# A change to a kernel

A Trainium2 kernel in raw Bass. Each change is traced through the code before it is run; then its result is given, and at the end why.

## The inputs

From the reference program:

~~~python
D_MODEL = 1024
BATCH = 1
SEQ = 256
DEPTH = 1
GRID_W = 64
CTX_LEN = 256
DA_HEADS = 4
DA_HEAD_DIM = 64
DA_V_DIM = 2 * DA_HEAD_DIM
DA_WIDTH = DA_HEADS * DA_V_DIM
HG_HEADS = 4
HG_HEAD_DIM = 128
HG_WIDTH = HG_HEADS * HG_HEAD_DIM
MIX_WIDTH = DA_WIDTH + HG_WIDTH
IN_WIDTH = 3 * DA_WIDTH + 5 * HG_WIDTH
SPLITS = (DA_WIDTH, 2 * DA_WIDTH, 3 * DA_WIDTH, 3 * DA_WIDTH + HG_WIDTH,
          3 * DA_WIDTH + 2 * HG_WIDTH, 3 * DA_WIDTH + 3 * HG_WIDTH, 3 * DA_WIDTH + 4 * HG_WIDTH)
CTX_KV_END = 3 * DA_WIDTH + 3 * HG_WIDTH
CTX_SPLITS = (DA_WIDTH, 2 * DA_WIDTH, 2 * DA_WIDTH + HG_WIDTH, 2 * DA_WIDTH + 2 * HG_WIDTH)
CHUNK = 64
Q_BLOCK = 128
N_EXPERTS = 16
CAPACITY_FACTOR = 2
EXPERT_FF = 1024
ROPE_THETA = 10000.0
NORM_EPS = 1e-6
DEPTH_2 = 2
N_MIXERS = 2
MLA_HEADS = 8
QK_NOPE = 128
QK_ROPE = 64
V_DIM = 128
Q_LORA = 256
KV_LORA = 128
MLA_WIDTH = MLA_HEADS * V_DIM
MLA_IN_WIDTH = Q_LORA + KV_LORA + QK_ROPE + MLA_WIDTH
ROPE_AXIS_DIM = QK_ROPE // 2
def setup_inputs(seed=0):
    out = dict(first_inputs(seed))
    for name, value in second_inputs(seed + 1).items():
        if name != "x":
            out[name + "_2"] = value
    return out
def setup_inputs(seed=0):
    import zlib
    import numpy as np
    out = dict(_drawn_inputs(seed))
    spreads = {}
    factors = {'norm_post_ffn': 3.835,
     'da_lambda_k2': 3.493,
     'ctx_2': 5.718,
     'norm_g_2': 8.0,
     'b_ada_2': 4.955,
     'mla_g_qa_2': 8.0,
     'mla_w_qup_2': 2.975,
     'mla_g_kva_2': 8.0,
     'final_g_2': 2.882}
    for name, (base, spread) in spreads.items():
        noise = np.random.default_rng([zlib.crc32(name.encode()), seed]).standard_normal(out[name].shape)
        drawn = base * np.exp(spread * noise) if base else spread * noise
        out[name] = jnp.asarray(drawn.astype(out[name].dtype))
    for name, factor in factors.items():
        out[name] = (out[name] * factor).astype(out[name].dtype)
    return out
~~~

## The kernel

This version passes the check below. Parts that the changes do not touch are left out, as marked.

~~~python
from contextlib import ExitStack
import numpy as np
import concourse.bass as bass
from concourse import mybir
ALU = mybir.AluOpType
ACT = mybir.ActivationFunctionType
F32 = mybir.dt.float32
U8 = mybir.dt.uint8
AX = mybir.AxisListType.X
P = 128
D = 1024
J = D // P
T = 256
TB = T // P
TN = 512
# ... lines 16 to 22 left out
MH = 8
# ... lines 24 to 56 left out
def fourier_constants():
    t = np.arange(T)
    a = 2 * np.pi * ((t[:, None] * t[None, :]) % T) / T
    cs = np.concatenate([np.cos(a)[:, 0:P + 1], np.sin(a)[:, 1:P]], 1) / np.sqrt(T)
# ... lines 61 to 70 left out
    out.append(np.eye(P, dtype=bool))
# ... lines 72 to 88 left out
LATE_MODS = [18, 19, 20, 21]
GATE_MODS = [4, 5, 10, 11, 16, 17, 22, 23]
LATER_GATES = GATE_MODS[5:]
class Steps:
    def __init__(self, eng, own, reached):
        self.eng, self.own, self.reached, self.last = eng, own, reached, None
    def did(self, ins, sem=None):
# ... lines 96 to 98 left out
        self.last = (s, self.reached[s.name])
    def settle(self):
        self.eng.wait_ge(*self.last)
def block_program(nc, a, out):
    ctx = ExitStack()
    with ctx:
        sems = {}
        def sem(name):
            if name not in sems:
                sems[name] = ctx.enter_context(nc.semaphore(name))
            return sems[name]
# ... lines 110 to 145 left out
        freed = [sem(f"freed{b}") for b in range(8)]
# ... lines 147 to 149 left out
        def claim(name, b):
            turns[name] = (b, used[b])
            used[b] += 1
        def pe_take(pe, name):
            b, n = turns[name]
            if n:
                pe.wait_ge(freed[b], n)
            return bank[b]
        def wait_filled(eng, name):
            b, n = turns[name]
            eng.wait_ge(filled[b], n + 1)
            return bank[b]
        def wait_copied(eng, name):
            b, n = turns[name]
            eng.wait_ge(freed[b], n + 1)
        def fills(ins, name):
            ins.then_inc(filled[turns[name][0]], 1)
        def frees(steps, ins, name):
            b, n = turns[name]
            ins.then_inc(freed[b], 1)
            steps.last = (freed[b], n + 1)
# ... lines 171 to 250 left out
        def wait_tile(pe, name, j=J, n=TN):
# ... lines 252 to 267 left out
        xr3 = xres[:, :].rearrange("p (b d) -> p b d", b=TB)
# ... lines 269 to 280 left out
        ssq = small[:, 0:8]
        rr = small[:, 8:16]
# ... lines 283 to 421 left out
        exp_base = list(used)
# ... lines 423 to 426 left out
                claim(("f", b, n), 4 + 2 * b + n)
        def late_claims():
# ... lines 429 to 438 stand in the diff
                claim(("g2", m), m)
            claim(("cqT",), 6)
# ... lines 441 to 444 left out
            for m in range(MH // 2):
# ... lines 446 to 448 left out
            for m in range(MH // 2):
                claim(("kn", m), (6, 7, 0, 1)[m])
            for b in range(TB):
                for g in range(2):
                    claim(("v2", b, g), (2, 3, 6, 7)[2 * b + g])
            claim(("late_columns",), 7)
            for n in range(MH * TB):
                claim(("s2", n), n % 4)
            for n in range(MH * TB):
# ... lines 458 to 461 left out
            for b in range(TB):
                for n in range(2):
                    claim(("y2", b, n), 2 * b + n)
# ... lines 465 to 470 left out
            for m in range(MH // 2):
# ... lines 472 to 476 left out
            for b in range(TB):
                for n in range(2):
                    claim(("y3", b, n), 2 * b + n)
# ... lines 480 to 485 left out
        G = [hT[:, i * D:(i + 1) * D] for i in range(4)]
        post_norm = (state, state1)
        c2 = ctxb[:, :].rearrange("p (b d) -> p b d", b=TB)
        uT = scr[:, 6144:8192].rearrange("p (j t) -> p j t", j=J)
# ... lines 490 to 492 left out
        xn = tmpb[:, :].rearrange("p (b d) -> p b d", b=TB)
        h2T = kT[:, :].rearrange("p (j t) -> p j t", j=J)
        router = qh[:, 0:J * 32].rearrange("p (j e) -> p j e", j=J)
        router4 = qh[:, 0:J * 32].rearrange("p (h j e) -> p h j e", h=2, j=4)[:, :, :, 0:E]
# ... lines 497 to 508 left out
        xin_cur = ilat[:, 0:256].rearrange("p (j c) -> p j c", j=J)
# ... lines 510 to 519 left out
        u2T = kT[:, :].rearrange("p (j t) -> p j t", j=J)
# ... lines 521 to 527 left out
        knT = ring[:, (SLOTS - 1) * SLOT:].rearrange("p (h t) -> p h t", h=MH)
        v2 = gates[:, 0:4096].rearrange("p (b n) -> p b n", b=2 * TB)
        qnT = ctxb[:, :].rearrange("p (h t) -> p h t", h=MH)
        qrope = vda[:, 0:1024]
        gT = tmpb[:, :].rearrange("p (h t) -> p h t", h=MH)
        oT = kT[:, :].rearrange("p (h t) -> p h t", h=MH)
# ... lines 534 to 538 left out
        gT3 = gates[:, 0:2048].rearrange("p (h t) -> p h t", h=MH)
        oT3 = gates[:, 2048:4096].rearrange("p (h t) -> p h t", h=MH)
# ... lines 541 to 549 left out
        JH = J // 2
        def expert_src(w, e, half):
            return w[bass.ds(e, 1), half * TN:(half + 1) * TN, :].rearrange("e (p j) n -> p (e j n)", p=P)
        def expert_view(s):
            return slot_view(s, JH, D)
        def expert_slot(s):
            return ring[:, s * SLOT:(s + 1) * SLOT]
        extra = [(0, 0, JH, gates[:, 0:JH * D]), (1, 0, 2, vda[:, :]), (1, 2, JH, kT[:, :]), (2, 0, 2, ctxb)]
# ... lines 558 to 564 left out
        def _(sp):
            sp.dma_start(rows, a["rows"]).then_inc(sem("rows_in"), 16)
            sp.dma_start(xr3, a["x"][0].rearrange("(b p) d -> p b d", p=P)).then_inc(sem("x_in"), 16)
# ... lines 568 to 587 left out
            def extra_tile(k):
                s, j0, j1, dst = extra[k]
                w, half = expert_tiles[s]
                sp.dma_start(dst, expert_src(w, 1, half)[:, j0 * D:j1 * D]).then_inc(sem(f"extra{s}"), 16)
            def expert_tile(e, s, j0=0):
# ... lines 593 to 595 left out
                sp.dma_start(expert_slot(s)[:, j0 * D:], expert_src(w, e, half)[:, j0 * D:]).then_inc(landed[s], 16)
# ... lines 597 to 623 left out
            for name, src, s in late:
# ... lines 625 to 627 left out
                elif held[s][0] == "ada":
                    sp.wait_ge(sem("late_mod"), LATE_MODS.index(held[s][1]) + 1)
# ... lines 630 to 633 left out
            for b in range(TB):
                sp.wait_ge(sem("result"), b + 1)
                sp.dma_start(out[0].rearrange("(b p) d -> p b d", p=P)[:, b, :], xr3[:, b, :])\
# ... lines 637 to 639 left out
        def _(pool):
            roots = [0]
            rooted = {}
            def root_inverse(c0, n, signal, parts=None, eps=None):
                roots[0] += 1
                for name, value in rooted.get("last", ()):
                    pool.wait_ge(sem(name), value)
                rooted[signal] = rooted.get(signal, 0) + 1
                rooted["last"] = ((signal, rooted[signal]),)
                pool.wait_ge(sem("mean_square"), roots[0])
                if eps is not None:
                    pool.tensor_tensor(meps[:, 0:n], ssq[:, c0:c0 + n], eps, ALU.add).then_inc(sem("mean_eps"), 1)
                elif parts is None:
                    pool.tensor_scalar(meps[:, 0:n], ssq[:, c0:c0 + n], EPS, None, ALU.add)\
                        .then_inc(sem("mean_eps"), 1)
                else:
                    pool.tensor_scalar(meps[:, 0:n], ssq[:, parts:parts + 1], ssq[:, parts + 1:parts + 2], EPS,
                                       ALU.add, ALU.add).then_inc(sem("mean_eps"), 1)
                pool.wait_ge(sem("mean_eps"), roots[0])
                pool.tensor_tensor(rr[:, c0:c0 + n], meps[:, 0:n], powers[:, 0:n], ALU.pow).then_inc(sem(signal), 1)
# ... lines 660 to 681 left out
            for i, row in enumerate((a["b_ada"][0, 2 * D:3 * D], a["b_ada"][0, 5 * D:6 * D],
                                     a["b_ada_2"][0, 2 * D:3 * D], a["b_ada_2"][1, 2 * D:3 * D])):
                pool.dma_start(G[i], row.partition_broadcast(P)).then_inc(sem("post_in"), 16)
# ... lines 685 to 687 left out
            pool.memset(qh[:, 0:J * 32], 0.0).then_inc(sem("router_set"), 1)
# ... lines 689 to 697 left out
            for b in range(TB):
                root_inverse(b, 1, "rstd_y", 2 * b)
# ... lines 700 to 711 left out
                                   ALU.mult).then_inc(sem("operands"), 1)
            for b in range(TB):
# ... lines 714 to 720 stand in the diff
            pool.dma_start(fgrow, a["final_g_2"].partition_broadcast(P)).then_inc(sem("fg_in"), 16)
            for k in range(2):
# ... lines 723 to 725 left out
        def _(pe):
            def sum_of(o, terms, start=True, stop=True):
                for i, (l, r) in enumerate(terms):
                    ins = pe.matmul(o, l, r, start=start and i == 0, stop=stop and i == len(terms) - 1)
                return ins
# ... lines 731 to 778 left out
            def heads_out(name, w, hs, rhs, n):
                o = pe_take(pe, name)
                for i, h in enumerate(hs):
                    ins = sum_of(o[:, i * n:(i + 1) * n], [(w[:, j, h * P:(h + 1) * P], rhs[j]) for j in range(J)])
                fills(ins, name)
            def tokens_out(name, w, x, b, n=TN, n0=0):
                o = pe_take(pe, name)
                fills(sum_of(o[:, 0:n], [(x[:, j, b * P:(b + 1) * P], w[:, j, n0:n0 + n]) for j in range(J)]), name)
            lat = [hT3[:, j, 0:T] for j in range(J)]
            def first_gate(h, half):
                o = pe_take(pe, ("z", 0, h)) if half == 0 else bank[turns[("z", 0, h)][0]]
                ins = sum_of(o[:, 0:T], [(w3[:, j, h * P:(h + 1) * P], lat[j])
# ... lines 791 to 822 left out
            for d in range(2):
                pe.wait_ge(sem("lfc_ready"), d + 1)
                tri = C(("after", "before")[d])
                for b in range(TB):
# ... lines 827 to 830 left out
                    fills(sum_of(o[:, :], terms), ("dsum", d, b))
# ... lines 832 to 944 left out
            def context_latent(b):
                w = wait_tile(pe, ("kvctx",), J, KVL + ROPE)
# ... lines 947 to 972 left out
            def heads_product(b, n, g, start, stop):
                o = pe_take(pe, ("y", b, n)) if start else bank[turns[("y", b, n)][0]]
                w = wait_tile(pe, ("out", n))
                ins = sum_of(o[:, :], [(mixT[g][:, jj, b * P:(b + 1) * P], w[:, 4 * g + jj, :]) for jj in range(4)],
# ... lines 977 to 994 left out
            for b in range(TB):
                pe.wait_ge(sem("x1_normed"), b + 1)
                for g in range(2):
                    turn_chunks(("x1T", b, g), xn[:, b, :], g, True)
# ... lines 999 to 1036 left out
            def gather(x):
                for b in range(TB):
                    for g in range(2):
                        ins = pe.matmul(bank[2][32 * g:32 * g + 32, :], x[:, b, :], xn[:, b, g * TN:(g + 1) * TN],
# ... lines 1041 to 1054 left out
            for s, j0, j1, x in extra:
                w1[s][j0:j1] = [x[:, j * D:(j + 1) * D] for j in range(j1 - j0)]
            def gate_up(e, n_done):
                pe.wait_ge(sem("xin_ready"), n_done + 1)
                pe.wait_ge(freed[0], n_done + exp_base[0])
                for half in range(2):
# ... lines 1061 to 1065 left out
                    for j in range(half * JH, half * JH + JH):
                        for t in range(4):
# ... lines 1068 to 1070 left out
                            ins = pe.matmul(bank[0][32 * t:32 * t + 32, :], xin_cur[:, j, :], x[:, n0:n0 + TN],
                                            start=j == 0, stop=j == J - 1)
                    ins.then_inc(filled[0] if half else gate_up_half, 1)
            def down(e, last=False):
                pe.wait_ge(freed[0], e + (exp_base[0] + 1))
                pe.wait_ge(sem("scatter_ready"), e + 1)
                pe.wait_ge(freed[1], e + exp_base[1])
# ... lines 1078 to 1080 left out
                pe.wait_ge(freed[1], e + (exp_base[1] + 1))
                if not last:
                    pe.wait_ge(sem("rows_ready"), e + 2)
                for n in range(2):
                    pe.wait_ge(freed[2 + n], e + exp_base[2 + n])
                for c in range(2):
# ... lines 1087 to 1090 left out
                                            w[4 + c][:, q, n * TN:(n + 1) * TN], start=c == 0, stop=c == 1)
                        if c:
                            ins.then_inc(filled[2 + n], 1)
# ... lines 1094 to 1103 stand in the diff
                            fills(ins, ("f", b, n))
                if not last:
                    ins.then_inc(sem("scattered"), 1)
            def next_gather(e):
                pe.wait_ge(sem("operands"), e + 1)
                pe.wait_ge(freed[2], e + exp_base[2])
                gather(onehot_cur)
            def next_operands(e):
                pe.wait_ge(sem("rows_ready"), e + 2)
                pe.wait_ge(freed[1], e + (exp_base[1] + 1))
# ... lines 1114 to 1116 left out
            for k in (1, 2):
                pe.wait_ge(freed[k], exp_base[k])
# ... lines 1119 to 1143 left out
            down(E - 1, last=True)
            scatter(E - 1, last=True)
            wkv = wait_tile(pe, ("kvup",), 1, MH * (NOPE + KVL))
# ... lines 1147 to 1154 left out
            def values_out(b, g):
                o = pe_take(pe, ("v2", b, g))
                fills(pe.matmul(o[:, :], ckv_all[:, b * P:(b + 1) * P], wvh[:, 4 * g:4 * g + 4, P:2 * P],
# ... lines 1158 to 1166 stand in the diff
                    turn_chunks((tag, b, g), xn[:, b, :], g)
            def block_turned(tag, b):
# ... lines 1169 to 1182 stand in the diff
                heads_out(("g2", m), w, (2 * (m % 2), 2 * (m % 2) + 1), lat2, T)
            mla_gate(0)
            mla_gate(1)
# ... lines 1186 to 1199 left out
            wq = wait_tile(pe, ("qup",), 2, MH * (NOPE + ROPE))
# ... lines 1201 to 1203 left out
            for k in range(2):
                o = pe_take(pe, ("qr", k))
                for i in range(4):
                    ins = sum_of(o[64 * (i % 2):64 * (i % 2) + 64, (i // 2) * T:(i // 2 + 1) * T],
# ... lines 1208 to 1211 left out
            def queries_out(m):
                o = pe_take(pe, ("qn", m))
                for i in range(2):
                    h = 2 * m + i
                    ins = sum_of(o[:, i * T:(i + 1) * T],
# ... lines 1217 to 1227 left out
            for m in range(MH // 2):
                keys_out("kn", m, ckv_all[:, 0:T])
            for b in range(TB):
                for g in range(2):
                    values_out(b, g)
            for m in range(MH // 2):
                wait_copied(pe, ("qn", m))
            def mla_scores(k):
                m, b = divmod(k, TB)
                if b == 0:
                    wait_copied(pe, ("knc", m))
# ... lines 1239 to 1245 left out
                for i in range(2):
                    ps = slice(64 * i, 64 * i + 64)
                    fills(pe.matmul(o[i][:, :], qrope[ps, m * T + b * P:m * T + (b + 1) * P], kp_all[ps, :],
                                    start=False, stop=True), ("s2", 2 * k + i))
            n_pairs = MH * TB // 2
            mla_scores(0)
            mla_scores(1)
            pe.wait_ge(sem("late_mod"), len(LATE_MODS))
            o = pe_take(pe, ("late_columns",))
            for k in range(len(LATE_MODS)):
# ... lines 1256 to 1260 left out
            for b in range(2 * TB):
                for g in range(2):
                    wait_copied(pe, ("v2", b, g))
            for k in range(n_pairs):
# ... lines 1265 to 1274 left out
                if b == TB - 1:
                    for i in range(2):
# ... lines 1277 to 1280 left out
                        fills(sum_of(o[:, 0:T], [(v2[:, q, h * P:(h + 1) * P], pTs[h % 4][:, q, :])
                                                 for q in range(4)]), ("o2", h))
            for h in range(MH):
                wait_copied(pe, ("o2", h))
            for b in range(TB):
                for n in range(2):
                    if (b, n) == (1, 1):
                        turn_block("x3T", 0, "x3_normed")
                    tokens_out(("y2", b, n), wait_tile(pe, ("mout", n)), oT, b)
            block_turned("x3T", 0)
            wf = [wait_tile(pe, ("fin", n)) for n in range(2)]
            tokens_out(("fz", 0, 0), wf[0], u2T, 0)
            turn_block("x3T", 1, "x3_normed")
            tokens_out(("fz", 0, 1), wf[1], u2T, 0)
            block_turned("x3T", 1)
            for n in range(2):
                tokens_out(("fz", 1, n), wf[n], u2T, 1)
            for m in range(MH // 2):
# ... lines 1299 to 1314 left out
            for m in range(4):
                o = pe_take(pe, ("fa", m))
                for i in range(2):
                    g = 2 * m + i
                    ins = sum_of(o[:, i * T:(i + 1) * T], [(z3[:, b, g * P:(g + 1) * P], fft[:, b * T:(b + 1) * T])
# ... lines 1320 to 1324 left out
            for b in range(TB):
                for n in range(2):
                    w = wait_tile(pe, ("fout", n))
                    o = pe_take(pe, ("y3", b, n))
                    for j in range(J):
                        if (b, n) == (0, 0) and j % 2 == 0:
                            pe.wait_ge(sem("mixed"), j // 2 + 1)
                        ins = pe.matmul(o[:, :], oT3[:, j, b * P:(b + 1) * P], w[:, j, :],
                                        start=j == 0, stop=j == J - 1)
                    fills(ins, ("y3", b, n))
        @block.scalar
        def _(act):
# ... lines 1337 to 1344 stand in the diff
            st.settle()
            def input_norm(s, x, name):
                act.wait_ge(sem(name), 16)
                for b in range(TB):
                    square(x[:, b, :], 2 * s + b, D, b == TB - 1)
# ... lines 1350 to 1357 left out
            input_norm(0, xr3, "x_in")
# ... lines 1359 to 1454 left out
            for b in range(2 * TB):
                o = wait_filled(act, ("v", b))
                frees(st, act.activation(v3[:, b, :], o[:, :], ACT.Copy), ("v", b))
                if b == 1:
                    act.wait_ge(sem("ctx2_in"), 16)
                    for i in range(TB):
                        square(c2[:, i, :], i, D, i == TB - 1)
# ... lines 1462 to 1465 left out
            def da_exp(n):
# ... lines 1467 to 1470 left out
                for i in range(2):
                    o = bank[turns[("s", b, h, i)][0]]
                    c = 2 * (n % 2) + i
                    frees(st, act.activation(pbuf[c], o[:, :], ACT.Exp, bias=mx[:, c:c + 1], scale=DH ** -0.5,
                                             accum_out=da_sums[:, 8 * i + n:8 * i + n + 1]), ("s", b, h, i))
# ... lines 1476 to 1481 left out
            for b in range(TB):
# ... lines 1483 to 1486 left out
                for h in range(HEADS):
                    square(o[:, h * P:(h + 1) * P], 4 * b + h, P, (b, h) == (TB - 1, HEADS - 1))
# ... lines 1489 to 1499 left out
            for n, (b, h) in enumerate(da):
# ... lines 1501 to 1504 left out
                if h == HEADS - 1:
# ... lines 1506 to 1510 left out
                    for i in range(HEADS):
                        square(o[:, i * P:(i + 1) * P], 4 * b + i, P, i == HEADS - 1)
# ... lines 1513 to 1519 left out
            for b in range(TB):
                take_mix(b, 0)
# ... lines 1522 to 1531 stand in the diff
                residual_norm(0, b)
            turned_modulated(("x1T",), h2T, FFN, bs=[0])
            for b in range(TB):
                o = wait_filled(act, ("kvc", b))
                square(o[:, 0:KVL], b, KVL, b == TB - 1)
            turned_modulated(("x1T",), h2T, FFN, bs=[1])
            act.wait_ge(sem("rstd_kvc"), 1)
            for b in range(TB):
                o = bank[turns[("kvc", b)][0]]
                st.did(act.activation(kvn[:, b, :], o[:, 0:KVL], ACT.Copy, scale=rr[:, b:b + 1]))
# ... lines 1542 to 1544 left out
            for b in range(TB):
                act.wait_ge(sem("logit_max"), b + 1)
                frees(st, act.activation(aff[:, b, :], bank[turns[("logit", b)][0]][:, 0:E], ACT.Exp,
                                         bias=mx[:, b:b + 1], accum_out=rs[:, b:b + 1]), ("logit", b))
# ... lines 1549 to 1551 left out
            def gate_exp(e):
                act.wait_ge(filled[0], e + (exp_base[0] + 1))
                act.activation(eg, bank[0][0:64, :], ACT.Silu).then_inc(sem("gate_silu"), 1)
            def hidden_turned(e):
                act.wait_ge(filled[1], e + (exp_base[1] + 1))
                act.activation(hmT, bank[1][:, :].rearrange("p (j n) -> p j n", j=4)[:, :, 0:64], ACT.Copy)\
                   .then_inc(freed[1], 1)
            def down_out(e):
                act.wait_ge(filled[2], e + (exp_base[2] + 1))
                act.activation(yb[0], bank[2][:, :], ACT.Copy).then_inc(freed[2], 1)
# ... lines 1562 to 1575 left out
            def take_keys(name, m, t0):
                o = wait_filled(act, (name, m))
                frees(st, act.activation(knT[:, 2 * m:2 * m + 2, t0:t0 + T],
# ... lines 1579 to 1597 stand in the diff
            for k in range(2):
                o = wait_filled(act, ("qr", k))
                frees(st, act.activation(qraw[:, k * TN:(k + 1) * TN], o[:, :], ACT.Copy), ("qr", k))
            for m in range(MH // 2):
                o = wait_filled(act, ("qn", m))
                frees(st, act.activation(ctxb[:, m * TN:(m + 1) * TN], o[:, :], ACT.Copy), ("qn", m))
            for m in range(MH // 2):
                take_keys("kn", m, 0)
            for b in range(TB):
                for g in range(2):
                    o = wait_filled(act, ("v2", b, g))
                    if g == 0:
                        frees(st, act.activation(v2[:, b, 0:TN], o[:, :], ACT.Copy), ("v2", b, g))
            def mla_exp(k):
                act.wait_ge(sem("mla_max"), k + 1)
                c = 2 * (k % 2)
                for i in range(2):
                    n = 2 * k + i
                    frees(st, act.activation(p2[n % 4], bank[turns[("s2", n)][0]][:, :], ACT.Exp,
                                             bias=mx[:, c + i:c + i + 1], scale=(NOPE + ROPE) ** -0.5,
                                             accum_out=rs[:, n % 4:n % 4 + 1]), ("s2", n))
            mla_exp(0)
            mla_exp(1)
            for k in range(MH * TB // 2):
# ... lines 1622 to 1630 left out
                if k + 2 < MH * TB // 2:
                    mla_exp(k + 2)
            for b in range(TB):
                residual_norm(2, b)
                turned_modulated(("x3T",), u2T, FNO, bs=[b])
# ... lines 1636 to 1638 left out
            for m in range(MH // 2):
# ... lines 1640 to 1650 left out
            for b in range(TB):
                residual_norm(3, b)
        @block.vector
        def _(dve):
            st = Steps(dve, sem("dve_step"), reached)
            def step(ins, signal=None):
                st.did(ins, sem(signal) if signal else None)
            def sigmoid_in_place(x, steps=2):
                step(dve.tensor_scalar(x, x, 1.0, None, ALU.add))
# ... lines 1660 to 1672 left out
            for l in range(2):
                for i in range(2):
                    c0 = (2 * l + i) * J
                    ins = dve.tensor_tensor(act_cols[l][:, :, i:i + 1].rearrange("p j m -> p (j m)"),
                                            cols[:, c0:c0 + J], ecol[:, c0:c0 + J], ALU.mult)
                    step(ins, "silu_c") if (l, i) == (1, 1) else step(ins)
            def input_norm(s):
                dve.wait_ge(sem("rstd_in"), s + 1)
                for b in range(TB):
                    c = 2 * s + b
                    step(dve.tensor_scalar((tm3, cx3)[s][:, b, :], (xr3, cx3)[s][:, b, :], rr[:, c:c + 1], None,
                                           ALU.mult), "normed")
            def turned_modulated(tag, dst, s, t0=0, bs=range(TB)):
                for b in bs:
                    name = tag + (b, 1)
                    o = wait_filled(dve, name)
                    for j in range(4, 8):
                        ins = dve.tensor_scalar(dst[:, j, t0 + b * P:t0 + (b + 1) * P],
                                                o[:, (j - 4) * P:(j - 3) * P], mc[:, s, 1, j:j + 1],
                                                mc[:, s, 0, j:j + 1], ALU.mult, ALU.add)
# ... lines 1693 to 1699 left out
            def mod_columns(i):
# ... lines 1701 to 1704 left out
                for r, s in enumerate(sets):
                    c0 = (2 * s + k) * J + 4 * half
                    ins = dve.tensor_tensor(modc[:, c0:c0 + 4], v[:, :, r:r + 1].rearrange("p j r -> p (j r)"),
                                            biasc[:, 4 * i:4 * i + 4], ALU.add)
                    frees(st, ins, ("modT", i)) if r == len(sets) - 1 else step(ins)
            def fold(s, norm, signal, js=slice(0, J)):
                st.settle()
                step(dve.scalar_tensor_tensor(mc[:, s, 1, js], mc[:, s, 1, js], 1.0, norm[:, js], ALU.add, ALU.mult),
                     signal)
                st.settle()
            for half in range(2):
                js = slice(4 * half, 4 * half + 4)
# ... lines 1717 to 1857 left out
            step(dve.tensor_tensor(level_sides(len(LEVELS))[0], kg[0], kg[1], ALU.add), "x_ready")
# ... lines 1859 to 1870 left out
            for s, x in enumerate((q3, k3)):
# ... lines 1872 to 1878 left out
                step(dve.tensor_tensor(x[:, :, 0:T], x[:, :, 0:T], rtmp.rearrange("p (a t) -> p a t", a=HEADS),
                                       ALU.add), "roped")
# ... lines 1881 to 1894 left out
            for b in range(TB):
                g_ = gb[:, b * TN:(b + 1) * TN]
                dve.wait_ge(sem("gb_tanh"), b + 1)
                frees(st, dve.scalar_tensor_tensor(g_, g_, 1.0, bank[turns[("g", b)][0]][:, :], ALU.add, ALU.mult),
# ... lines 1899 to 1904 left out
            for b in range(TB):
                step(dve.tensor_scalar(c2[:, b, :], c2[:, b, :], rr[:, b:b + 1], None, ALU.mult), "c2_normed")
            def recurrent_out():
                dve.wait_ge(sem("rstd_oh"), 1)
                for b in range(TB):
                    o = wait_filled(dve, ("oh", b))
                    for h in range(HEADS):
                        ins = dve.scalar_tensor_tensor(mix[:, b, TN + h * P:TN + (h + 1) * P],
                                                       o[:, h * P:(h + 1) * P], rr[:, 4 * b + h:4 * b + h + 1],
# ... lines 1914 to 1927 left out
            def gate_rows(n):
# ... lines 1929 to 1932 left out
                cs = slice(half * TN, (half + 1) * TN)
                frees(st, dve.tensor_tensor(G[i][:, cs], o[:, :], G[i][:, cs], ALU.add), ("gt", GATE_MODS[n]))
                if i < 2:
                    st.settle()
                    step(dve.tensor_tensor(G[i][:, cs], G[i][:, cs], post_norm[i][:, cs], ALU.mult))
            def da_difference(n):
# ... lines 1939 to 1947 left out
                step(dve.scalar_tensor_tensor(pbuf[c], pbuf[c + 1], cf[:, c + 1:c + 2], pbuf[c], ALU.mult, ALU.add),
# ... lines 1949 to 1957 left out
            for n, (b, h) in enumerate(da):
# ... lines 1959 to 1966 left out
                if h == HEADS - 1:
                    dve.wait_ge(sem("rstd_o"), b + 1)
                    o = bank[turns[("o", b)][0]]
                    for i in range(HEADS):
                        ins = dve.scalar_tensor_tensor(mix[:, b, i * P:(i + 1) * P], o[:, i * P:(i + 1) * P],
                                                       rr[:, 4 * b + i:4 * b + i + 1], subln[:, :], ALU.mult, ALU.mult)
                        frees(st, ins, ("o", b)) if i == HEADS - 1 else step(ins)
# ... lines 1974 to 1998 stand in the diff
            frees(st, dve.tensor_copy(logit_parts, o[:, 0:T]), ("logits",))
            for b in range(TB):
# ... lines 2001 to 2022 left out
            step(dve.tensor_tensor_scan(work, affT, affT, 0.0, ALU.add, ALU.max))
# ... lines 2024 to 2038 left out
            def tokens_out(e, turned):
# ... lines 2040 to 2046 left out
                dve.tensor_tensor(x, x, mod[0], ALU.add).then_inc(sem("xin_ready"), 1)
# ... lines 2048 to 2057 left out
            def hidden_product(e):
                dve.wait_ge(sem("gate_silu"), e + 1)
                dve.tensor_tensor(hm, eg, bank[0][64:P, :], ALU.mult).then_inc(freed[0], 1)
            def down_out(e):
                dve.wait_ge(filled[3], e + (exp_base[3] + 1))
                dve.tensor_copy(yb[1], bank[3][:, :]).then_inc(freed[3], 1)
# ... lines 2064 to 2068 left out
                hidden_product(e)
                rows_out(e + 1)
                down_out(e)
# ... lines 2072 to 2086 stand in the diff
                step(dve.tensor_scalar(cqn[:, b, :], o[:, 0:QL], rr[:, b:b + 1], None, ALU.mult))
                step(dve.tensor_scalar(kvl[:, b, :], o[:, QL:QL + KVL], rr[:, 2 + b:3 + b], None, ALU.mult))
                frees(st, dve.tensor_copy(kpl[:, b, :].rearrange("p (a n) -> p a n", a=2),
                                          o[:, QL + KVL:448].rearrange("p (a n) -> p a n", a=1)
                                          .broadcast_to([P, 2, ROPE])), ("pa", b))
            st.settle()
            step(dve.memset(cf[:, 8:9], 0.0), "lat_normed")
            def late_product(k):
                name = ("ada", LATE_MODS[k])
                s = slot_of[name]
                dve.wait_ge(landed[s], 16 * (turn_of[name] + 1))
                w, total, col = slot_view(s, J, TN), late_sums[k], act_cols[1]
                step(dve.tensor_scalar(total, w[:, 0, :], col[:, 0, 0:1], None, ALU.mult))
                for j in range(1, J):
                    st.settle()
# ... lines 2102 to 2108 stand in the diff
                frees(st, ins, ("cqT",)) if c else step(ins)
            o = wait_filled(dve, ("ckT",))
            step(dve.tensor_scalar(ckv_all[:, 0:T], o[:, 0:T], colof("g_kva"), None, ALU.mult))
# ... lines 2112 to 2119 stand in the diff
            frees(st, dve.tensor_tensor(rt[:, 0:T], o[:, 0:T], sn, ALU.mult), ("krot",))
            step(dve.tensor_tensor(kp_all[:, 0:T], kp_all[:, 0:T], cs_, ALU.mult))
            st.settle()
            step(dve.tensor_tensor(kp_all[:, 0:T], kp_all[:, 0:T], rt[:, 0:T], ALU.add))
            twice = lambda x: x.rearrange("p (a t) -> p a t", a=1).broadcast_to([P, 2, T])
            pairs = lambda x: x.rearrange("p (a t) -> p a t", a=2)
            for k in range(2):
# ... lines 2127 to 2132 left out
                step(dve.tensor_tensor(qrope[:, k * TN:(k + 1) * TN], q_, rt, ALU.add), "qk2_ready" if k else None)
            for b in range(TB):
                o = wait_filled(dve, ("v2", b, 1))
                frees(st, dve.tensor_copy(v2[:, b, TN:2 * TN], o[:, :]), ("v2", b, 1))
            for m in range(MH // 2):
# ... lines 2138 to 2162 left out
            for k in range(MH * TB // 2):
                m, b = divmod(k, TB)
                if k + 1 < MH * TB // 2:
                    mla_normalise(k + 1)
                if k == 0:
                    o = wait_filled(dve, ("late_columns",))
                    i = LATE_MODS[0]
                    frees(st, dve.tensor_tensor(modc[:, 2 * FNO * J:2 * (FNO + 1) * J],
                                                o[:, 0:32].rearrange("p (j r) -> p j r", r=2)[:, :, 0:1]
                                                .rearrange("p j r -> p (j r)"),
                                                biasc[:, 4 * i:4 * i + 16], ALU.add), ("late_columns",))
                    fold(FNO, ng[:, J:2 * J], None)
                if k + 2 < MH * TB // 2:
                    mla_max(k + 2)
                if b == 0 and m:
                    gated_out(2 * m - 2)
                    gated_out(2 * m - 1)
            gated_out(MH - 2)
# ... lines 2181 to 2187 stand in the diff
                o = wait_filled(dve, ("fz", b, 1))
                frees(st, dve.tensor_copy(z3[:, b, TN:2 * TN], o[:, :]), ("fz", b, 1))
            for m in range(MH // 2):
                wait_copied(dve, ("fg", m))
            for m in range(4):
# ... lines 2193 to 2195 left out
                ends = slice(0, P + 1, P)
                step(dve.tensor_tensor(om[:, :, ends], fbT[m][:, :, ends], gm[:, :, ends], ALU.mult))
                step(dve.tensor_tensor(om[:, :, 1:P], even, odd, ALU.add))
                step(dve.tensor_tensor(om[:, :, T - 1:P:-1], even, odd, ALU.subtract))
                st.settle()
                step(dve.tensor_tensor(om[:, :, 1:P], om[:, :, 1:P], gm[:, :, 1:P], ALU.mult))
# ... lines 2202 to 2208 stand in the diff
_ROW_SOURCES = {"c": "c", "c_ctx": "c_ctx", "c_2": "c_2", "c_ctx_2": "c_ctx_2", "pre_mix": "norm_pre_mix",
                "pre_ffn": "norm_pre_ffn", "norm_g_2": "norm_g_2", "lower": "hg_lower_bound",
# ... lines 2211 to 2215 left out
def build(nc, arrays):
# ... lines 2217 to 2219 left out
    out = nc.dram_tensor("out_dram", (1, T, D), F32, kind="ExternalOutput").ap()
    block_program(nc, a, out)
def laid_out(inputs):
# ... lines 2223 to 2228 left out
    ffn = slice(4 * FFN_MODS[0], 4 * FFN_MODS[-1] + 4)
# ... lines 2230 to 2240 left out
~~~

## The check

Each version is built for the chip and then run in the instruction-level simulator with its race detector on. The run must end, and the outputs must be finite and agree with the reference within bounds. A version can fail by a data race, a semaphore race, a deadlock, NaN or inf, wrong values, a read of memory that it has not written, or a refusal by the build. The simulator fills memory that was never written with NaN and refuses most reads of bytes that still belong to an earlier tile.

## Change 1, to the kernel above

~~~diff
--- before.py
+++ after.py
@@ -429,10 +429,10 @@
             for m in range(MH // 2):
                 claim(("knc", m), m)
             for k in range(2 * TB):
-                claim(("v2", TB + k // 2, k % 2), 4 + k)
+                claim(("v2", TB + k // 2, k % 2), k)
             for b in range(TB):
                 for g in range(2):
-                    claim(("x2T", b, g), (2 * b + g) % 4)
+                    claim(("x2T", b, g), 4 + 2 * b + g)
             for b in range(TB):
                 claim(("pa", b), 4 + b)
             for m in range(MH // 2):
@@ -714,7 +714,7 @@
                 root_inverse(b, 1, "rstd_y", 2 * b)
             for b in range(TB):
                 root_inverse(4 + b, 1, "rstd_x", 4 + 2 * b)
-            pool.wait_ge(sem("x_updated"), 4 * TB)
+            wait_copied(pool, ("f", TB - 1, 1))
             root_inverse(0, 2 * TB, "rstd_lat")
             pool.dma_start(fft, a["fft"]).then_inc(sem("fft_in"), 16)
             wait_filled(pool, ("o2", MH - 1))
@@ -1094,10 +1094,10 @@
                     if not c:
                         ins.then_inc(down_half, 1)
             def scatter(e, first=False, last=False):
-                for n in range(2):
-                    pe.wait_ge(freed[2 + n], e + (exp_base[2 + n] + 1))
-                for n in range(2):
-                    for b in range(TB):
+                for b in range(TB):
+                    for n in range(2):
+                        if b == 0:
+                            pe.wait_ge(freed[2 + n], e + (exp_base[2 + n] + 1))
                         ins = pe.matmul(bank[4 + 2 * b + n][:, :], s_cur[:, b * P:(b + 1) * P], yb[n],
                                         start=first, stop=last)
                         if last:
@@ -1158,9 +1158,8 @@
                                 start=True, stop=True), ("v2", b, g))
             for m in range(MH // 2):
                 keys_out("knc", m, ckv_ctx)
-            for b in range(TB, 2 * TB):
-                for g in range(2):
-                    values_out(b, g)
+            for g in range(2):
+                values_out(TB, g)
             def turn_block(tag, b, normed):
                 pe.wait_ge(sem(normed), b + 1)
                 for g in range(2):
@@ -1169,14 +1168,18 @@
                 for g in range(2):
                     wait_copied(pe, (tag, b, g))
             turn_block("x2T", 0, "x2_normed")
+            values_out(TB + 1, 0)
+            turn_block("x2T", 1, "x2_normed")
             w = wait_tile(pe, ("min", 0), J, 448)
-            block_turned("x2T", 0)
             o = pe_take(pe, ("pa", 0))
-            sum_of(o[:, 0:448], [(u2T[:, j, 0:P], w[:, j, :]) for j in range(4)], stop=False)
-            turn_block("x2T", 1, "x2_normed")
-            fills(sum_of(o[:, 0:448], [(u2T[:, j, 0:P], w[:, j, :]) for j in range(4, J)], start=False), ("pa", 0))
+            for g in range(2):
+                wait_copied(pe, ("x2T", 0, g))
+                ins = sum_of(o[:, 0:448], [(u2T[:, j, 0:P], w[:, j, :]) for j in range(4 * g, 4 * g + 4)],
+                             start=g == 0, stop=g == 1)
+            fills(ins, ("pa", 0))
             block_turned("x2T", 1)
             tokens_out(("pa", 1), w, u2T, 1, 448)
+            values_out(TB + 1, 1)
             lat2 = [u2T[:, j, :] for j in range(J)]
             def mla_gate(m):
                 w = wait_tile(pe, ("min", 1 + m // 2))
@@ -1337,8 +1340,9 @@
             st = Steps(act, sem("act_step"), reached)
             def square(src, c, width, last=False):
                 n = src.shape[1]
+                signal = "mean_square" if last is True else last
                 st.did(act.activation(junk[:, 0:n], src, ACT.Square, scale=float(width) ** -0.5,
-                                      accum_out=ssq[:, c:c + 1]), sem("mean_square") if last else None)
+                                      accum_out=ssq[:, c:c + 1]), sem(signal) if signal else None)
                 st.settle()
             wait_copied(act, "rows")
             st.did(act.activation(ecol[:, 0:32], cols[:, 0:32], ACT.Exp, scale=-1.0), sem("exp_c"))
@@ -1522,10 +1526,13 @@
             def branch_norm(tag, b):
                 for n in range(2):
                     o = wait_filled(act, (tag, b, n))
-                    square(o[:, :], 2 * b + n, D, n == 1)
+                    square(o[:, :], 2 * b + n, D, "mean_square" if n else "branch_squared")
             def residual_norm(k, b):
                 for n in range(2):
-                    act.wait_ge(sem("x_updated"), 2 * (TB * k + b) + n + 1)
+                    if k < 2:
+                        wait_copied(act, ("yf"[k], b, n))
+                    else:
+                        act.wait_ge(sem("x_updated"), 2 * (TB * (k - 2) + b) + n + 1)
                     square(xr3[:, b, n * TN:(n + 1) * TN], 4 + 2 * b + n, D, n == 1)
             for b in range(TB):
                 branch_norm("y", b)
@@ -1579,19 +1586,22 @@
                                          o[:, :].rearrange("p (h t) -> p h t", h=2), ACT.Copy), (name, m))
             for b in range(TB):
                 branch_norm("f", b)
-            for m in range(2, MH // 2):
-                take_keys("knc", m, T)
-            for b in range(TB):
-                residual_norm(1, b)
-            for k in range(2 * TB):
+            def take_values(k):
                 name = ("v2", TB + k // 2, k % 2)
                 o = wait_filled(act, name)
                 frees(st, act.activation(v2[:, name[1], name[2] * TN:(name[2] + 1) * TN], o[:, :], ACT.Copy), name)
+            residual_norm(1, 0)
+            take_keys("knc", 0, T)
+            take_keys("knc", 1, T)
+            residual_norm(1, 1)
             turned_modulated(("x2T",), u2T, MLA)
+            for k in range(3):
+                take_values(k)
             for b in range(TB):
                 o = wait_filled(act, ("pa", b))
                 square(o[:, 0:QL], b, QL)
                 square(o[:, QL:QL + KVL], 2 + b, KVL, b == TB - 1)
+            take_values(3)
             for m in range(MH // 2):
                 o = wait_filled(act, ("g2", m))
                 frees(st, act.activation(tmpb[:, m * TN:(m + 1) * TN], o[:, :], ACT.Silu), ("g2", m))
@@ -1974,25 +1984,34 @@
                     st.settle()
                     step(dve.memset(cf[:, 8:9], 0.0), "mix_ready")
             step(dve.memset(hidden_rows[64:P], 0.0))
-            def add_branch(tag, i, b, norm):
-                if norm:
-                    dve.wait_ge(sem("rstd_y"), norm)
+            def add_branch(tag, i, b):
                 for n in range(2):
                     o = wait_filled(dve, (tag, b, n))
                     cs = slice(n * TN, (n + 1) * TN)
-                    if norm:
-                        ins = dve.scalar_tensor_tensor(xn[:, b, cs], o[:, :], rr[:, b:b + 1], G[i][:, cs],
-                                                       ALU.mult, ALU.mult)
-                    else:
-                        ins = dve.tensor_tensor(xn[:, b, cs], o[:, :], G[i][:, cs], ALU.mult)
-                    frees(st, ins, (tag, b, n))
+                    frees(st, dve.tensor_tensor(xn[:, b, cs], o[:, :], G[i][:, cs], ALU.mult), (tag, b, n))
                     st.settle()
                     step(dve.tensor_tensor(xr3[:, b, cs], xr3[:, b, cs], xn[:, b, cs], ALU.add), "x_updated")
+            branch_root = {("y", 0): 7, ("y", 1): 9, ("f", 0): 12, ("f", 1): 13}
+            def add_normed(tag, i, b):
+                for n in range(2):
+                    o = wait_filled(dve, (tag, b, n))
+                    cs = slice(n * TN, (n + 1) * TN)
+                    if n:
+                        dve.wait_ge(sem("mean_square"), branch_root[tag, b])
+                    else:
+                        dve.wait_ge(sem("branch_squared"), 2 * i + b + 1)
+                    step(dve.tensor_tensor(xn[:, b, cs], o[:, :], G[i][:, cs], ALU.mult))
+                st.settle()
+                dve.wait_ge(sem("rstd_y"), 2 * i + b + 1)
+                for n in range(2):
+                    cs = slice(n * TN, (n + 1) * TN)
+                    frees(st, dve.scalar_tensor_tensor(xr3[:, b, cs], xn[:, b, cs], rr[:, b:b + 1], xr3[:, b, cs],
+                                                       ALU.mult, ALU.add), (tag, b, n))
             def normalise(k, b, signal):
                 dve.wait_ge(sem("rstd_x"), TB * k + b + 1)
                 step(dve.tensor_scalar(xn[:, b, :], xr3[:, b, :], rr[:, 4 + b:5 + b], None, ALU.mult), signal)
             for b in range(TB):
-                add_branch("y", 0, b, b + 1)
+                add_normed("y", 0, b)
                 normalise(0, b, "x1_normed")
             turned_modulated(("x1T",), h2T, FFN)
             o = wait_filled(dve, ("logits",))
@@ -2072,15 +2091,17 @@
             tokens_out(E - 1, "turned")
             hidden_product(E - 1)
             down_out(E - 1)
-            for m in range(2):
+            def take_keys(m):
                 o = wait_filled(dve, ("knc", m))
                 frees(st, dve.tensor_copy(knT[:, 2 * m:2 * m + 2, T:2 * T],
                                           o[:, :].rearrange("p (h t) -> p h t", h=2)), ("knc", m))
             for b in range(TB):
-                add_branch("f", 1, b, TB + b + 1)
-            for b in range(TB):
-                normalise(1, b, "x2_normed")
+                add_normed("f", 1, b)
+            normalise(1, 0, "x2_normed")
+            take_keys(2)
+            normalise(1, 1, "x2_normed")
             turned_modulated(("x2T",), u2T, MLA)
+            take_keys(3)
             dve.wait_ge(sem("rstd_lat"), 1)
             for b in range(TB):
                 o = bank[turns[("pa", b)][0]]
@@ -2102,7 +2123,6 @@
                     step(dve.scalar_tensor_tensor(total, w[:, j, :], col[:, j, 0:1], total, ALU.mult, ALU.add),
                          "late_mod" if j == J - 1 else None)
             late_product(0)
-            late_product(1)
             o = wait_filled(dve, ("cqT",))
             for c in range(2):
                 ins = dve.tensor_scalar(cqT[:, c, :], o[:, c * T:(c + 1) * T], colof("g_qa")[:, c:c + 1], None, ALU.mult)
@@ -2112,8 +2132,8 @@
             frees(st, dve.tensor_copy(kp_all[:, 0:T], o[:, T:2 * T]), ("ckT",))
             st.settle()
             step(dve.memset(cf[:, 8:9], 0.0), "latT_ready")
-            late_product(2)
-            late_product(3)
+            for k in range(1, len(LATE_MODS)):
+                late_product(k)
             st.settle()
             cs_, sn = C("cos"), C("sin")
             o = wait_filled(dve, ("krot",))
@@ -2181,7 +2201,7 @@
             gated_out(MH - 1)
             st.settle()
             for b in range(TB):
-                add_branch("y2", 2, b, 0)
+                add_branch("y2", 2, b)
                 normalise(2, b, "x3_normed")
                 turned_modulated(("x3T",), u2T, FNO, bs=[b])
             for b in range(TB):
@@ -2202,7 +2222,7 @@
                 step(dve.tensor_tensor(om[:, :, P + 1:T], om[:, :, P + 1:T], gm[:, :, P + 1:T], ALU.mult), "mixed")
             dve.wait_ge(sem("fg_in"), 16)
             for b in range(TB):
-                add_branch("y3", 3, b, 0)
+                add_branch("y3", 3, b)
                 dve.wait_ge(sem("rstd_x"), TB * 3 + b + 1)
                 step(dve.scalar_tensor_tensor(xr3[:, b, :], xr3[:, b, :], rr[:, 4 + b:5 + b], fgrow,
                                               ALU.mult, ALU.mult), "result")
~~~

### Trace

1. The hunks, in order.
 - `late_claims`: context `v2` turns move from banks 4..7 to 0..3; `x2T` turns move from 0..3 to 4..7.
 - Pool: `x_updated` >= 8 becomes `wait_copied(pool, ("f", TB - 1, 1))`, that is, freed[7].
 - PE `scatter`: b becomes the outer loop; freed[2] and freed[3] waits apply at b == 0 only.
 - PE: `values_out(3, 0)` and `(3, 1)` are spread out; `pa` 0 (bank 4) is summed in one place; the `("min", 0)` wait is later.
 - ACT `square`: a string names the semaphore. `branch_norm` gives `branch_squared` at n = 0. `residual_norm` waits on freed turns for k < 2 and on renumbered `x_updated` otherwise.
 - ACT and DVE: key halves swap (ACT 0,1; DVE 2,3), and values are taken after `x2T`.
 - DVE: `add_normed` writes xn before rstd_y, then updates xr3 in a fused op.
 - DVE: `late_product(1)` moves after `latT_ready`. `add_branch` loses `norm`.

2. Bank turns. Bank 0: knc 0, v2(2,0), g2 0. Bank 1: knc 1, v2(2,1), g2 1. Bank 2: knc 2, v2(3,0), g2 2. Bank 3: knc 3, v2(3,1), g2 3. Bank 4: f(0,0), x2T(0,0), pa 0. Bank 5: f(0,1), x2T(0,1), pa 1. Bank 6: f(1,0), x2T(1,0), cqT. Bank 7: f(1,1), x2T(1,1). PE takes knc 0..3, v2(2,0), v2(2,1), x2T 0, v2(3,0), x2T 1, pa 0, pa 1, v2(3,1), then the gates. Each bank's takes follow its claims. Every bank has as many turns here as before, so later names keep their counts. The numbering closes.

3. Can the new order lock? PE at v2(2,0) needs knc 0 freed by ACT, after `residual_norm(1, 0)`. That needs f(0,n) freed by DVE, whose rstd_y >= 3 comes from Pool after ACT's f0 squares. None of these needs v2. PE at x2T 0 needs `x2_normed` 1; DVE waits for rstd_x 3, fed by `residual_norm(1, 0)`. PE at v2(3,0) needs knc 2, which DVE takes just after that normalise. x2T 1 needs `normalise(1, 1)`, fed by ACT after knc 0 and 1, already filled.

4. Further on: ACT's `turned_modulated` frees x2T(0,0), x2T(1,0); DVE frees x2T(0,1), x2T(1,1). PE then fills pa 0 and pa 1. ACT first takes v2(2,0), (2,1), (3,0), all issued before pa, then squares pa. PE's v2(3,1) needs knc 3, taken by DVE before its rstd_lat wait. ACT's `take_values(3)` follows its pa squares, so rstd_lat does not depend on it. g2 0 needs v2(2,0) freed, done. No cycle.

5. pa 0 group: g = 0 gives start at j = 0 and no stop; g = 1 gives no start and stop at j = 7. `wait_copied(x2T, 0, 0)` covers u2T j 0..3 from ACT and (0,1) covers j 4..7 from DVE. Nothing else writes bank 4 in between. `block_turned("x2T", 1)` precedes pa 1, so the lat2 readers have all blocks.

6. Does `add_normed` collide with ACT in PSUM? The Trainium skill's PSUM page makes even two reads of one bank and quadrant an error. ACT squares bank (tag,b,0) and increments `branch_squared`, then squares (tag,b,1) and increments `mean_square`. DVE waits 2*i+b+1 = 1, 2, 3, 4 against increments y0, y1, f0, f1. The n = 0 count matches.

7. Is `branch_root` right? `mean_square` increments: input norms 1, 2; ctx2 3; oh and the two o blocks 4, 5, 6; y0 7; x(0,0) 8; y1 9; x(0,1) 10; kvc 11; f0 12; f1 13; then x 14, 15 and pa 16. The table 7, 9, 12, 13 agrees. Only ACT increments this semaphore in printed code, in order, so no ambiguous increment meets the wait. A `square` call in an omitted line could change this, but the printed ones account for every number.

8. `square` with booleans: True gives "mean_square"; False remains False and gives None. The comparisons passed are Python bools. Closed.

9. Hazards inside `add_normed`. Both tensor_tensor ops write xn; `st.settle()` waits for the second, and VectorE's queue is strict FIFO, so the first is done too. The fused op then reads PSUM nowhere: xn, rr and xr3 are SBUF, all at partition 0, so quadrants agree. rr[b] is read after rstd_y 1..4, matching Pool's four roots. G reads come after settled work behind `mix_ready`, which y's fill depends on for G[0].

10. xn is now written before the root. For f, earlier readers are PE gathers, issued before the last scatter; f(0,0) filled implies they finished, as MATMULs complete in program order. For y, n = 0 may be written once y(b,0) is filled and squared. PE readers issued earlier are done by then, and ACT's earlier work too. For b = 1 the xn half differs from the one x1T 0 reads.

11. Does `residual_norm` see updated xr3? The freed increment is attached to the op writing xr3[:, b, cs], and ACT waits for that turn. `normalise` waits rstd_x, downstream of both. For k = 2, 3 the waits are 1..8 and add_branch for y2, y3 gives 8 increments. No printed waiter keeps an old count; lines of SP and Pool left out cannot be checked.

12. Pool's rr overwrite. rstd_lat writes rr[0:4]; the last DVE readers of rr[0], rr[1] are the fused ops. freed[7] turn of f(1,1) is on the last of them, and FIFO covers the rest. rstd_kvc writes rr[0:2] after `mean_square` 11, which follows `residual_norm(0, 1)` and so y(1,1) freed. rr[4:6] is not touched by rstd_lat. Closed.

13. Scatter: at b = 0 n = 0 it waits freed[2], at n = 1 freed[3]; b = 1 reuses both. `scattered` stays on the last matmul. For the last expert f fills in the order (0,0), (0,1), (1,0), (1,1), matching ACT.

14. Keys and values: readers wait `wait_copied(knc, m)` and all `v2`, whichever engine copies. `kvup` is still read later by `keys_out("kn", ...)`, so the moved `values_out(3, 1)` does not outlive its slot. DVE writes ckv_all[:, 0:T] only; v2(3,1) reads columns above T. g2's Silu writes tmpb only after PE is past the x2T turns.

15. `late_product(1)` now follows the cqT and ckT reads. Could SP wait for `late_mod` 2 before a tile that PE needs for cqT? PE needs only kvup, min 0 and min 1 in printed lines before it. The order of `late` is left out, so this cannot be settled; products 2 and 3 sat at this place already. PE waits for all four only at `late_columns`, after latT_ready. Sums are settled as before.

16. Values: (o*G)*rr + x equals the old (o*rr)*G + x up to fp32 rounding.

17. Weighing: no fault is found. The riskiest new access is DVE reading a branch bank near ACT's square, closed by `dve.wait_ge(sem("mean_square"), branch_root[tag, b])` and the `branch_squared` wait. What stays open is the hidden `late` order and any hidden `x_updated` wait. The forecast is a pass.

Verdict before the run: it passes the check (chance of passing: 84 in 100).

### Result

The version passed the check. It also gave the right result on a Trainium2 chip.

## Why change 1 passed

A near version deadlocked:

~~~text
DeadlockException: Deadlock detected!
simulate(): machine quiescent with 50 timeline(s) still parked — deadlock:
  core 0 I-125: parked on SemWait { wait: SyncWait { sync_type: semaphore, id: 101, ant_name: Some("filled1"), wait_mode: sem_ge_imm, wait_value: Some(20), wait_reg: None }, receive_overhead_ns: 0 }
  core 0 I-1464: parked on SemWait { wait: SyncWait { sync_type: semaphore, id: 108, ant_name: Some("freed0"), wait_mode: sem_ge_imm, wait_value: Some(19), wait_reg: None }, receive_overhead_ns: 29 }
[cut]
~~~

From that version to this one:

~~~diff
--- before.py
+++ after.py
@@ -715,5 +715,5 @@
             for b in range(TB):
                 root_inverse(4 + b, 1, "rstd_x", 4 + 2 * b)
-            pool.wait_ge(sem("x_updated"), 4 * TB)
+            wait_copied(pool, ("f", TB - 1, 1))
             root_inverse(0, 2 * TB, "rstd_lat")
             pool.dma_start(fft, a["fft"]).then_inc(sem("fft_in"), 16)
@@ -1530,5 +1530,8 @@
             def residual_norm(k, b):
                 for n in range(2):
-                    act.wait_ge(sem("x_updated"), 2 * (TB * k + b) + n + 1)
+                    if k < 2:
+                        wait_copied(act, ("yf"[k], b, n))
+                    else:
+                        act.wait_ge(sem("x_updated"), 2 * (TB * (k - 2) + b) + n + 1)
                     square(xr3[:, b, n * TN:(n + 1) * TN], 4 + 2 * b + n, D, n == 1)
             for b in range(TB):
@@ -2003,6 +2006,6 @@
                 for n in range(2):
                     cs = slice(n * TN, (n + 1) * TN)
-                    step(dve.scalar_tensor_tensor(xr3[:, b, cs], xn[:, b, cs], rr[:, b:b + 1], xr3[:, b, cs],
-                                                  ALU.mult, ALU.add), "x_updated")
+                    frees(st, dve.scalar_tensor_tensor(xr3[:, b, cs], xn[:, b, cs], rr[:, b:b + 1], xr3[:, b, cs],
+                                                       ALU.mult, ALU.add), (tag, b, n))
             def normalise(k, b, signal):
                 dve.wait_ge(sem("rstd_x"), TB * k + b + 1)
~~~

`add_normed` leaves `add_branch`'s `frees` pattern. Its two products into `xn` read the branch banks, and only the last op carries `frees(st, ..., (tag, b, n))`. That op reads `xn`, `rr` and `xr3`, no PSUM, yet it must raise `freed` for the bank. It runs after `st.settle()`, so the bank reads are done by then. ACT's reads are covered by `branch_squared`, by `branch_root` (7, 9, 12, 13) and by the `rstd_y` wait.

The near version put `step(..., "x_updated")` on that op. The four `y` turns and four `f` turns were then never counted in `freed`. `pe_take` waits `freed[b] >= n`, and the expert loop waits `freed` at `exp_base` plus an offset, so any later waiter on such a bank asks for a count that cannot be reached. The message shows `freed0` parked at 19 and `filled1` at 20. Likely the first is a PE wait left short by an uncounted `y` turn, and the second a consumer of a fill PE never issued; the message names neither engine, and the `y` claims are not printed.

The other two hunks follow: `x_updated` now comes only from `y2` and `y3`, so ACT renumbers to 1..8 and Pool waits for the `f(1,1)` turn. The rule is from the code: every claimed turn must raise `freed` once. The chip run was also right.

The trace in hindsight. The forecast was right. Step 11 decided it ("The freed increment is attached to the op writing xr3"), with step 3's chain through "f(0,n) freed by DVE" and step 2's turn counts. It treats the increment mainly as ordering for `xr3`; that a missing one starves later takes of the bank is not spelled out.

The `mean_square` recount gives 7, 9, 12, 13, and the `x_updated` waits are 1..4 and 5..8.

Step 9 (`mix_ready` before `y` fills), step 10 (earlier `xn` users) and step 15 (order of `late`) rest partly on left-out lines, as does step 11 for hidden `x_updated` waits. The pass settles the doubts about a `late_mod` deadlock and a stale `x_updated` count.

To carry over. When a change splits a PSUM read from the final update, check that each claimed bank turn still raises its `freed` semaphore exactly once, after all reads of the bank, and that waits on the signal it replaces are renumbered or moved.
